# A change to a kernel

A Trainium2 kernel in Tile. Each change is traced through the code before it is run; then its result is given, and at the end why.

## The inputs

From the reference program:

~~~python
D_MODEL = 1024
BATCH = 1
SEQ = 2048
DEPTH = 2
N_A_LAYERS = DEPTH // 2
N_B_LAYERS = DEPTH - N_A_LAYERS
LRU_WIDTH = D_MODEL * 3 // 2
LRU_BLOCKS = 16
LRU_BLOCK_W = LRU_WIDTH // LRU_BLOCKS
CONV_WIDTH = 4
LRU_C = 8.0
N_Q_HEADS = 16
N_KV_HEADS = 2
GROUP = N_Q_HEADS // N_KV_HEADS
HEAD_DIM = 64
ATT_WIDTH = N_Q_HEADS * HEAD_DIM
WINDOW = 128
BLOCK = 128
EPS = 1e-6
kernel_name = "yoco_rglru_swa_sink_alibi_trunk"
_drawn_inputs = setup_inputs
def setup_inputs(seed: int = 0) -> dict:
    key = jax.random.key(seed)
    ks = jax.random.split(key, 20)
    nA, nB, R, D = N_A_LAYERS, N_B_LAYERS, LRU_WIDTH, D_MODEL
    f32 = jnp.float32
    nrm = lambda k, shape, s: jax.random.normal(k, shape, f32) * s
    x = jax.random.normal(ks[0], (BATCH, SEQ, D), f32)
    a_norm_g = 1.0 + nrm(ks[1], (nA, D), 0.02)
    a_w_in = nrm(ks[2], (nA, D, 2 * R), D ** -0.5)
    a_conv_w = nrm(ks[3], (nA, CONV_WIDTH, R), CONV_WIDTH ** -0.5)
    a_conv_b = nrm(ks[4], (nA, R), 0.01)
    a_gate_r_w = nrm(ks[5], (nA, LRU_BLOCKS, LRU_BLOCK_W, LRU_BLOCK_W), LRU_BLOCK_W ** -0.5)
    a_gate_r_b = nrm(ks[6], (nA, R), 0.01)
    a_gate_i_w = nrm(ks[7], (nA, LRU_BLOCKS, LRU_BLOCK_W, LRU_BLOCK_W), LRU_BLOCK_W ** -0.5)
    a_gate_i_b = nrm(ks[8], (nA, R), 0.01)
    a8 = jax.random.uniform(ks[9], (nA, R), f32, 0.9, 0.999)
    a0 = a8 ** (1.0 / LRU_C)
    a_lambda = jnp.log(a0) - jnp.log1p(-a0)
    a_w_out = nrm(ks[10], (nA, R, D), R ** -0.5)
    kv_norm_g = 1.0 + nrm(ks[11], (D,), 0.02)
    w_kv = nrm(ks[12], (D, 2 * N_KV_HEADS * HEAD_DIM), D ** -0.5)
    k_norm_g = 1.0 + nrm(ks[13], (HEAD_DIM,), 0.02)
    b_norm_g = 1.0 + nrm(ks[14], (nB, D), 0.02)
    b_w_in = nrm(ks[15], (nB, D, 2 * ATT_WIDTH), D ** -0.5)
    q_norm_g = 1.0 + nrm(ks[16], (nB, HEAD_DIM), 0.02)
    sinks = nrm(ks[17], (nB, N_Q_HEADS), 0.5)
    b_w_out = nrm(ks[18], (nB, ATT_WIDTH, D), ATT_WIDTH ** -0.5)
    return {"x": x, "a_norm_g": a_norm_g, "a_w_in": a_w_in, "a_conv_w": a_conv_w,
            "a_conv_b": a_conv_b, "a_gate_r_w": a_gate_r_w, "a_gate_r_b": a_gate_r_b,
            "a_gate_i_w": a_gate_i_w, "a_gate_i_b": a_gate_i_b, "a_lambda": a_lambda,
            "a_w_out": a_w_out, "kv_norm_g": kv_norm_g, "w_kv": w_kv, "k_norm_g": k_norm_g,
            "b_norm_g": b_norm_g, "b_w_in": b_w_in, "q_norm_g": q_norm_g, "sinks": sinks,
            "b_w_out": b_w_out}
def setup_inputs(seed=0):
    import zlib
    import numpy as np
    out = dict(_drawn_inputs(seed))
    spreads = {}
    factors = {'a_norm_g': 5.232,
     'a_gate_r_b': 8.0,
     'a_gate_i_b': 8.0,
     'kv_norm_g': 8.0,
     'k_norm_g': 8.0,
     'b_norm_g': 8.0,
     'q_norm_g': 8.0,
     'sinks': 64.0}
    for name, (base, spread) in spreads.items():
        noise = np.random.default_rng([zlib.crc32(name.encode()), seed]).standard_normal(out[name].shape)
        drawn = base * np.exp(spread * noise) if base else spread * noise
        out[name] = __import__('jax').numpy.asarray(drawn.astype(out[name].dtype))
    for name, factor in factors.items():
        out[name] = (out[name] * factor).astype(out[name].dtype)
    return out
~~~

## The kernel

This version passes the check below. Parts that the changes do not touch are left out, as marked.

~~~python
import math
from contextlib import ExitStack
import numpy as np
import concourse.bass as bass
import concourse.tile as tile
from concourse import mybir
from concourse.masks import make_identity
from concourse._compat import with_exitstack
F32 = mybir.dt.float32
F16 = mybir.dt.float16
I32 = mybir.dt.int32
U32 = mybir.dt.uint32
AF = mybir.ActivationFunctionType
ALU = mybir.AluOpType
AX = mybir.AxisListType
P = 128
S = 2048
D = 1024
R = 1536
NB = S // P
KD = D // P
KR = R // P
CH = 512
NCH = S // CH
NTRI = 4
HEADS = 16
HD = 64
EPS = 1e-6
GCOLS = 576
NEG = -3.0e38
LN2_15 = 15.0 * math.log(2.0)
DEBUG = ()
@with_exitstack
def trunk(ctx, tc, x, wA, gw, par, gains, woA, wkv, wB, woB, vec, alib, out, dbg=None):
    nc = tc.nc
    dbg = dbg or {}
    act, dve, pool, pe = nc.scalar, nc.vector, nc.gpsimd, nc.tensor
    cp = ctx.enter_context(tc.tile_pool(name="cp", bufs=1))
    dr = ctx.enter_context(tc.tile_pool(name="dr", bufs=1, space=bass.MemoryType.DRAM))
    psA = ExitStack()
    psum = [psA.enter_context(tc.tile_pool(name="psA", bufs=1, space=bass.MemoryType.PSUM))]
    id16 = cp.tile([P, P], F16, name="id16")
    make_identity(nc, id16)
    id32 = cp.tile([P, P], F32, name="id32")
    make_identity(nc, id32)
    ones = cp.tile([P, P], F32, name="ones")
    dve.memset(ones, 1.0)
    mhalf = cp.tile([P, HEADS], F32, name="mhalf")
    dve.memset(mhalf, -0.5)
    gain = cp.tile([P, 3 * KD], F32, name="gain")
    nc.sync.dma_start(gain, gains)
    gabs = cp.tile([P, 3 * KD], F32, name="gabs")
    dve.scalar_tensor_tensor(gabs, gain, -1.0, gain, ALU.mult, ALU.max)
    pr = cp.tile([P, KR, 8], F32, name="pr")
    nc.sync.dma_start(pr, par.rearrange("p (t c) -> p t c", c=8))
    yD = dr.tile([NB, P, KR, P], F32, name="yD")
    x1D = dr.tile([NB, P, D], F32, name="x1D")
    def pst(shape, dt, tag, name, bufs):
        return psum[0].tile(shape, dt, tag=tag, name=name, bufs=bufs)
    cnt = [0]
    def uniq(s):
        cnt[0] += 1
        return f"{s}_{cnt[0]}"
    def floor2(mx, n, tag, keep):
        tp = pst([n, P], F32, "tp", uniq("f2t"), 2)
        pe.transpose(tp, mx, id32)
        m1 = cp.tile([n, 1], F32, tag="f2m", name=uniq("f2m"), bufs=2)
        dve.tensor_reduce(m1, tp, AX.X, ALU.max)
        m2 = cp.tile([n, 1], F32, tag="f2n", name=uniq("f2n"), bufs=2)
        dve.tensor_scalar(m2, m1, 1e-30, None, ALU.max)
        m3 = cp.tile([n, 1], F32, tag="f2o", name=uniq("f2o"), bufs=2)
        dve.tensor_scalar(m3.bitcast(U32), m2.bitcast(U32), 0x7F800000, None, ALU.bitwise_and)
        dg = cp.tile([n, n], F32, tag="f2d", name=uniq("f2d"), bufs=2)
# ... lines 74 to 77 left out
    def col(name, n=1):
        return cp.tile([P, n], F32, tag=f"{name}{n}", name=uniq(name), bufs=2)
    def mm(o, lhsT, rhs, start, stop):
        pe.matmul(o, lhsT, rhs, start=start, stop=stop, skip_group_check=True)
    cabs = cp.tile([P, KR, 5], F32, name="cabs")
    dve.scalar_tensor_tensor(cabs, pr[:, :, 0:5], -1.0, pr[:, :, 0:5], ALU.mult, ALU.max)
    csum = cp.tile([P, KR], F32, name="csum")
    dve.tensor_reduce(csum, cabs[:, :, 0:4], AX.X, ALU.add)
    cmx = cp.tile([P, 2], F32, name="cmx")
    dve.tensor_reduce(cmx[:, 0:1], csum, AX.X, ALU.max)
    dve.tensor_reduce(cmx[:, 1:2], cabs[:, :, 4], AX.X, ALU.max)
    cb2 = cp.tile([P, 2], F32, name="cb2")
    floor2(cmx, 2, "c", cb2)
    nlam = cp.tile([P, KR], F32, name="nlam")
    lamv = pr[:, :, 7]
    dve.tensor_scalar(nlam, lamv, -1.0, None, ALU.mult)
    nal = cp.tile([P, KR], F32, name="nal")
    dve.tensor_tensor(nal, nlam, lamv, ALU.min)
    ee = cp.tile([P, KR], F32, name="ee")
    act.activation(ee, nal, AF.Exp)
    e2 = cp.tile([P, KR], F32, name="e2")
    dve.tensor_scalar(e2, ee, 2.0, None, ALU.add)
    e3 = cp.tile([P, KR], F32, name="e3")
    dve.reciprocal(e3, e2)
    sv = cp.tile([P, KR], F32, name="sv")
    dve.tensor_tensor(sv, ee, e3, ALU.mult)
    s2 = cp.tile([P, KR], F32, name="s2")
    dve.tensor_tensor(s2, sv, sv, ALU.mult)
    hn = cp.tile([P, KR], F32, name="hn")
# ... lines 107 to 111 left out
    sp = cp.tile([P, KR], F32, name="sp")
    dve.tensor_scalar(sp, nlam, 0.0, None, ALU.max)
    dve.scalar_tensor_tensor(sp, hn, 2.0, sp, ALU.mult, ALU.add)
    cneg = cp.tile([P, KR], F32, name="cneg")
    dve.tensor_scalar(cneg, sp, -8.0, None, ALU.mult)
    chalf = cp.tile([P, KR], F32, name="chalf")
    dve.tensor_scalar(chalf, sp, 4.0, None, ALU.mult)
    wp = ctx.enter_context(tc.tile_pool(name="wp", bufs=1))
    def wtile(name):
        return wp.tile([P, 2, 3072], F16, tag="W", name=name, bufs=4)
    def absmax_rows(src, nk, gcol, dest):
        a = col("amx", nk)
        dve.tensor_reduce(a, src, AX.X, ALU.max, apply_absolute_value=True)
        dve.tensor_tensor(a, a, gabs[:, gcol : gcol + nk], ALU.mult)
        dve.tensor_reduce(dest, a, AX.X, ALU.max)
    def split_rows(src, nk, gcol, inv, hi, lo):
        gs = col("gs", nk)
        dve.tensor_scalar(gs, gain[:, gcol : gcol + nk], inv, 16384.0, ALU.mult, ALU.mult)
        for k in range(nk):
            act.activation(hi[:, k], src[:, k], AF.Copy, scale=gs[:, k : k + 1])
            dve.scalar_tensor_tensor(lo[:, k], src[:, k], gs[:, k : k + 1], hi[:, k], ALU.mult, ALU.subtract)
    def split_flat(src, scale, hi, lo):
        act.activation(hi, src, AF.Copy, scale=scale)
        dve.scalar_tensor_tensor(lo, src, scale, hi, ALU.mult, ALU.subtract)
    def norm_block(pool_, xb, dest, tags, htags=("xhl", 1)):
        ss = col("ss")
        jk = pool_.tile([P, D], F32, tag=tags[0], name=uniq("jk"), bufs=tags[1])
        act.activation(jk, xb, AF.Square, accum_out=ss)
        var = col("var")
        dve.tensor_scalar(var, ss, 1.0 / D, EPS, ALU.mult, ALU.add)
        rs = col("rs")
        pool.tensor_tensor(rs, var, mhalf[:, 0:1], ALU.pow)
        r10 = col("r10")
        dve.tensor_scalar(r10, rs, 1024.0, None, ALU.mult)
        hl = pool_.tile([P, 2, D], F16, tag=htags[0], name=uniq("xhl"), bufs=htags[1])
        split_flat(xb, r10, hl[:, 0], hl[:, 1])
        transpose_to(hl, dest)
    def transpose_to(hl, dest):
        for w in range(2):
            tp = pst([P, KD, P], F16, "tp", uniq("xt"), 2)
            for k in range(KD):
                pe.transpose(tp[:, k], hl[:, w, k * P : (k + 1) * P], id16)
            if w == 0:
                act.copy(dest[:, w], tp)
            else:
                dve.tensor_copy(dest[:, w], tp)
    ymx = cp.tile([P, KR * NCH], F32, name="ymx")
    with tc.tile_pool(name="xn", bufs=1) as xp, tc.tile_pool(name="p1", bufs=1) as p1:
        xnT = [xp.tile([P, 2, KD, CH], F16, name=f"xnT{c}") for c in range(NCH)]
        def load_chunk(c):
            for b in range(CH // P):
                xb = p1.tile([P, D], F32, tag="st", name=uniq("xb"), bufs=3)
                nc.sync.dma_start(xb, x[c * CH + b * P : c * CH + (b + 1) * P, :])
                norm_block(p1, xb, xnT[c][:, :, :, b * P : (b + 1) * P], ("st", 3))
        def stage(g, part):
            st = []
            for h in range(2):
                t = p1.tile([P, 4, 384], F32, tag="st", name=uniq("st"), bufs=3)
                c0 = part * R + g * 384
                nc.sync.dma_start(
                    t, wA[:, c0 : c0 + 384].rearrange("(k p) c -> p k c", p=P)[:, 4 * h : 4 * h + 4]
                )
                st.append(t)
            return st
# ... lines 176 to 191 left out
        def prep_gates(g):
            st = p1.tile([P, 2 * GCOLS], F32, tag="st", name=uniq("gst"), bufs=3)
# ... lines 194 to 202 left out
            w = p1.tile([P, 2, 2, GCOLS], F16, tag="gw", name=uniq("gw"), bufs=2)
            split_flat(st, sc, w[:, 0].rearrange("p a b -> p (a b)"), w[:, 1].rearrange("p a b -> p (a b)"))
            return w, pw
        def prep(g):
# ... lines 207 to 222 left out
            cw = cp.tile([P, 3, 5], F32, tag="cwS", name=uniq("cwS"), bufs=2)
# ... lines 224 to 232 left out
        PASSES = ((0, 0), (0, 1), (1, 0))
        def proj(w, j, c, name):
            o = pst([P, CH], F32, "mm", name, 6)
            n = 0
            for wi, xi in PASSES:
                for k in range(KD):
                    mm(o, w[:, wi, k, j * P : (j + 1) * P], xnT[c][:, xi, k, :], n == 0, n == 3 * KD - 1)
                    n += 1
            return o
        uhist = xp.tile([P, KR, 3], F32, name="uhist")
        hlast = xp.tile([P, KR], F32, name="hlast")
        def unit(g, c, W):
            xs, hls = [], []
            for j in range(3):
                t = 3 * g + j
                o = proj(W["wx"], j, c, uniq("pu"))
                u = p1.tile([P, CH + 3], F32, tag="u", name=uniq("u"), bufs=3)
# ... lines 250 to 256 left out
                xc = p1.tile([P, CH], F32, tag="xc", name=uniq("xc"), bufs=4)
# ... lines 258 to 261 left out
                hl = p1.tile([P, 2, CH], F16, tag="hl", name=uniq("hl"), bufs=4)
# ... lines 263 to 267 left out
            for j in range(3):
                o = proj(W["wg"], j, c, uniq("pg"))
                gs = p1.tile([P, CH], F32, tag="gs", name=uniq("gs"), bufs=4)
# ... lines 271 to 274 left out
            for w in range(2):
# ... lines 276 to 287 left out
                for j in range(3):
                    t = 3 * g + j
                    v = p1.tile([P, CH], F32, tag="ri"[w], name=uniq("ri"), bufs=4)
# ... lines 291 to 294 left out
            for j in range(3):
                t = 3 * g + j
                q = p1.tile([P, CH], F32, tag="q", name=uniq("q"), bufs=3)
# ... lines 298 to 304 left out
            for j in range(3):
# ... lines 306 to 310 left out
                h = p1.tile([P, CH], F32, tag="h", name=uniq("h"), bufs=2)
# ... lines 312 to 324 left out
        W = prep(0)
        load_chunk(0)
        for g in range(NTRI):
# ... lines 328 to 333 left out
            if g + 1 < NTRI:
                W = Wn
        omx = cp.tile([P, KR], F32, name="omx")
        for k in range(KR):
            st = p1.tile([P, D], F32, tag="st", name=uniq("wst"), bufs=3)
# ... lines 339 to 342 left out
        pwo = cp.tile([P, 1], F32, name="pwo")
        floor2(om, 1, "w", pwo)
        iwo = cp.tile([P, 1], F32, name="iwo")
        dve.reciprocal(iwo, pwo)
        swo = cp.tile([P, 1], F32, name="swo")
        dve.tensor_scalar(swo, iwo, 16384.0, None, ALU.mult)
    bw = ctx.enter_context(tc.tile_pool(name="bw", bufs=1))
    wq = [bw.tile([P, 2, 2, 2 * D], F16, name=f"wq{i}") for i in range(4)]
    wk = bw.tile([P, 2, KD, 256], F16, name="wk")
    vecs = bw.tile([P, 144], F32, name="vecs")
    nc.sync.dma_start(vecs, vec)
    with tc.tile_pool(name="p2", bufs=1) as p2:
        wo = []
        for q4 in range(4):
            st = p2.tile([P, 3072], F32, tag="wst", name=uniq("wst"), bufs=2)
# ... lines 358 to 366 left out
        py = cp.tile([P, 1], F32, name="py")
        floor2(ym, 1, "w", py)
        iy = cp.tile([P, 1], F32, name="iy")
        dve.reciprocal(iy, py)
        sy = cp.tile([P, 1], F32, name="sy")
        dve.tensor_scalar(sy, iy, 16384.0, None, ALU.mult)
        cA = cp.tile([P, 1], F32, name="cA")
        dve.tensor_scalar(cA, py, pwo, 2.0**-28, ALU.mult, ALU.mult)
        def out_block(b):
            yb = p2.tile([P, KR * P], F32, tag="yb", name=uniq("yb"), bufs=2)
            nc.sync.dma_start(yb, yD[b].rearrange("p t n -> p (t n)"))
            xb = p2.tile([P, D], F32, tag="xb", name=uniq("xb"), bufs=2)
            nc.sync.dma_start(xb, x[b * P : (b + 1) * P, :])
            yh = p2.tile([P, 2, KR * P], F16, tag="yh", name=uniq("yh"), bufs=2)
# ... lines 381 to 399 left out
        def prep_rows(load, pieces, gcol, key):
# ... lines 401 to 406 left out
            pw = bw.tile([P, 1], F32, name=f"pw_{key}")
# ... lines 408 to 414 left out
        def load_kv(i, dst):
            st = p2.tile([P, KD, 256], F32, tag="bst", name=uniq("bst"), bufs=2)
            nc.sync.dma_start(st, wkv.rearrange("(k p) c -> p k c", p=P))
            return (st, KD, wk[:, 0], wk[:, 1]) if dst else (st, KD)
        def load_wB(half):
            def f(i, dst):
                st = p2.tile([P, 2, D], F32, tag="bst", name=uniq("bst"), bufs=2)
                nc.sync.dma_start(
                    st,
                    wB[2 * i * P : (2 * i + 2) * P, half * D : (half + 1) * D].rearrange("(k p) c -> p k c", p=P),
                )
                if not dst:
                    return st, 2
                v = wq[i][:, :, :, half * D : (half + 1) * D]
                return st, 2, v[:, 0], v[:, 1]
            return f
# ... lines 431 to 440 left out
        for i in range(4):
            st = p2.tile([P, 2048], F32, tag="bst", name=uniq("bst"), bufs=2)
# ... lines 443 to 449 left out
        pwb = bw.tile([P, 1], F32, name="pwb")
        floor2(m, 1, "w", pwb)
        iwb = bw.tile([P, 1], F32, name="iwb")
        dve.reciprocal(iwb, pwb)
        swb = bw.tile([P, 1], F32, name="swb")
# ... lines 455 to 458 left out
    psum[0] = ctx.enter_context(tc.tile_pool(name="psB", bufs=1, space=bass.MemoryType.PSUM))
    p3 = ctx.enter_context(tc.tile_pool(name="p3", bufs=1))
    wob = []
    for i in range(3):
        w = wtile(uniq("wob")).rearrange("p a (k c) -> p a k c", k=3)
        wob.append(w)
    for k in range(KD):
        st = p3.tile([P, D], F32, tag="f4", name=uniq("wst"), bufs=2)
        nc.sync.dma_start(st, woB[k * P : (k + 1) * P, :])
        split_flat(st, swb, wob[k // 3][:, 0, k % 3], wob[k // 3][:, 1, k % 3])
    gg = p3.tile([P, HD], F32, name="gg")
    dve.scalar_tensor_tensor(gg, vecs[:, 0:64], 0.125, vecs[:, 64:128], ALU.mult, ALU.mult)
    ggm = p3.tile([P, 1], F32, name="ggm")
    dve.tensor_reduce(ggm, gg, AX.X, ALU.max, apply_absolute_value=True)
    dve.tensor_scalar(ggm, ggm, 2.0**-20, None, ALU.max)
    pgg = p3.tile([P, 1], F32, name="pgg")
    dve.tensor_scalar(pgg.bitcast(U32), ggm.bitcast(U32), 0x7F800000, None, ALU.bitwise_and)
    igg = p3.tile([P, 1], F32, name="igg")
    dve.reciprocal(igg, pgg)
    gk = p3.tile([P, HD], F32, name="gk")
    dve.tensor_scalar(gk, gg, igg, 2048.0, ALU.mult, ALU.mult)
    ssc = p3.tile([P, 1], F32, name="ssc")
    dve.tensor_scalar(ssc, pgg, 2.0**-22, None, ALU.mult)
    iss = p3.tile([P, 1], F32, name="iss")
    dve.tensor_scalar(iss, igg, 2.0**22, None, ALU.mult)
    al = p3.tile([P, HEADS * P], F32, name="al")
    nc.sync.dma_start(al, alib)
    dve.tensor_scalar(al, al, iss, None, ALU.mult)
    tri = p3.tile([P, P], F32, name="tri")
    pool.affine_select(tri, ones, [[1, P]], ALU.is_gt, 0.0, base=0, channel_multiplier=-1)
    negt = p3.tile([P, P], F32, name="negt")
    dve.tensor_scalar(negt, tri, NEG, None, ALU.mult)
    mask = p3.tile([P, P], I32, name="mask")
    dve.tensor_copy(mask, tri)
    ones16 = p3.tile([P, 1], F32, name="ones16")
    dve.memset(ones16, 1.0)
    def eps_of(key, name):
        i = p3.tile([P, 1], F32, name=name + "i")
        dve.reciprocal(i, pB[key])
        e = p3.tile([P, 1], F32, name=name)
        dve.tensor_scalar(i, i, 2.0**24, None, ALU.mult)
        dve.tensor_tensor(e, i, i, ALU.mult)
        dve.tensor_scalar(e, e, EPS, None, ALU.mult)
        return e
    epsk = eps_of("kv", "epsk")
    epsq = eps_of("q", "epsq")
    gscB = p3.tile([P, 1], F32, name="gscB")
    dve.tensor_scalar(gscB, pB["g"], 2.0**-24, None, ALU.mult)
    cB = p3.tile([P, 1], F32, name="cB")
    dve.tensor_scalar(cB, pwb, pB["kv"], 2.0**-31, ALU.mult, ALU.mult)
    kT = [None] * (NB + 1)
    vs = [None] * (NB + 1)
    PASSES = ((0, 0), (0, 1), (1, 0))
    def proj3(xT, w, n0, n1, name, tag="mm", bufs=3):
        o = pst([P, n1 - n0], F32, tag, name, bufs)
        i = 0
        for xi, wi in PASSES:
            for k in range(KD):
                mm(o, xT[:, xi, k, :], w(wi, k)[:, n0:n1], i == 0, i == 3 * KD - 1)
                i += 1
        return o
    def qrow(wi, k):
        return wq[k // 2][:, wi, k % 2, :]
    def kvrow(wi, k):
        return wk[:, wi, k, :]
    st = {}
    def stage_a(b):
        d = {}
        st[b] = d
        xb = p3.tile([P, D], F32, tag="x1", name=uniq("x1"), bufs=2)
        nc.sync.dma_start(xb, x1D[b])
        d["x1"] = xb
        xT = p3.tile([P, 2, KD, P], F16, tag="T4", name=uniq("xT"), bufs=2)
        norm_block(p3, xb, xT, ("f4", 2), ("h4", 2))
        kv = proj3(xT, kvrow, 0, 256, uniq("pkv"))
        jk = p3.tile([P, D], F32, tag="f4", name=uniq("jk"), bufs=2)
        kss = col("kss", 2)
        for h in range(2):
            act.activation(jk[:, 0:64], kv[:, h * 64 : h * 64 + 64], AF.Square, accum_out=kss[:, h : h + 1])
        kva = col("kva", 2)
        dve.tensor_scalar(kva, kss, 1.0 / HD, epsk, ALU.mult, ALU.add)
        rk = col("rk", 2)
        pool.tensor_tensor(rk, kva, mhalf[:, 0:2], ALU.pow)
        kn = p3.tile([P, 2, HD], F32, tag="kn", name=uniq("kn"), bufs=1)
        kd = p3.tile([P, 2, 2, 2, HD], F16, tag="kd", name=uniq("kd"), bufs=1)
        for h in range(2):
            dve.scalar_tensor_tensor(kn[:, h], kv[:, h * 64 : h * 64 + 64], rk[:, h : h + 1], gk, ALU.mult, ALU.mult)
        for r in range(2):
            pool.tensor_copy(kd[:, :, 0, r], kn)
        for r in range(2):
            pool.tensor_tensor(kd[:, :, 1, r], kn, kd[:, :, 0, 0], ALU.subtract)
        kt = p3.tile([P, 2, 2, 2, P], F16, tag="kT", name=uniq("kT"), bufs=2)
        tp = pst([P, 4, P], F16, "tp", uniq("kt"), 2)
        for h in range(2):
            for w in range(2):
                pe.transpose(tp[:, 2 * h + w], kd[:, h, w].rearrange("p r d -> p (r d)"), id16)
        act.copy(kt[:, :, :, 1, :], tp.rearrange("p (h w) n -> p h w n", h=2))
        if b == 0:
            pool.memset(kt[:, :, :, 0, :], 0.0)
        else:
            pool.tensor_copy(kt[:, :, :, 0, :], st[b - 1]["kT"][:, :, :, 1, :])
        d["kT"] = kt
        v32 = p3.tile([P, 2, HD], F32, tag="v32", name=uniq("v32"), bufs=2)
        act.activation(v32, kv[:, 128:256].rearrange("p (h d) -> p h d", h=2), AF.Copy, scale=2.0**-21)
        vt = p3.tile([P, 2, 2, 2, HD], F16, tag="vt", name=uniq("vt"), bufs=2)
        pool.tensor_copy(vt[:, 0, :, 0], v32)
        pool.tensor_tensor(vt[:, 0, :, 1], v32, vt[:, 0, :, 0], ALU.subtract)
        vd = p3.tile([P, 2, HD], F32, tag="vd", name=uniq("vd"), bufs=1)
        if b == 0:
            pool.tensor_scalar(vd, v32, -1.0, None, ALU.mult)
        else:
            pool.tensor_tensor(vd, st[b - 1]["v32"], v32, ALU.subtract)
        pool.tensor_copy(vt[:, 1, :, 0], vd)
        pool.tensor_tensor(vt[:, 1, :, 1], vd, vt[:, 1, :, 0], ALU.subtract)
        d["v32"], d["vt"] = v32, vt
        qp = [proj3(xT, qrow, n * CH, n * CH + CH, uniq("pq")) for n in range(2)]
        qss = col("qss", HEADS)
        for n in range(2):
            act.activation(jk[:, n * CH : n * CH + CH], qp[n], AF.Square)
        dve.tensor_reduce(qss, jk.rearrange("p (h d) -> p h d", d=HD), AX.X, ALU.add)
        qva = col("qva", HEADS)
        dve.tensor_scalar(qva, qss, 1.0 / HD, epsq, ALU.mult, ALU.add)
        rq = col("rq", HEADS)
        pool.tensor_tensor(rq, qva, mhalf, ALU.pow)
        rq2 = col("rq2", HEADS)
        dve.tensor_scalar(rq2, rq, 2048.0, None, ALU.mult)
        qn = p3.tile([P, HEADS, HD], F32, tag="f4", name=uniq("qn"), bufs=2)
        for n in range(2):
            dve.tensor_tensor(
                qn[:, 8 * n : 8 * n + 8],
                qp[n].rearrange("p (h d) -> p h d", d=HD),
                rq2[:, 8 * n : 8 * n + 8].unsqueeze(2).to_broadcast([P, 8, HD]),
                ALU.mult,
            )
        qh = p3.tile([P, HEADS, 2, HD], F16, tag="h4", name=uniq("qh"), bufs=2)
        act.copy(qh[:, :, 0], qn)
        dve.tensor_tensor(qh[:, :, 1], qn, qh[:, :, 0], ALU.subtract)
        qT = p3.tile([P, HEADS, P], F16, tag="qT", name=uniq("qT"), bufs=2)
        for n in range(2):
            tp = pst([P, 8, P], F16, "tp", uniq("qt"), 2)
            for h in range(8):
                pe.transpose(tp[:, h], qh[:, 8 * n + h].rearrange("p r d -> p (r d)"), id16)
            (act.copy if n == 0 else dve.tensor_copy)(qT[:, 8 * n : 8 * n + 8], tp)
        d["qT"] = qT
        gp = [proj3(xT, qrow, D + n * CH, D + n * CH + CH, uniq("pg")) for n in range(2)]
        gs = p3.tile([P, D], F32, tag="gs", name=uniq("gs"), bufs=2)
        for n in range(2):
            sl = gs[:, n * CH : n * CH + CH]
            act.activation(sl, gp[n], AF.Sigmoid, scale=gscB)
            dve.scalar_tensor_tensor(sl, gp[n], gscB, sl, ALU.mult, ALU.mult)
        d["gs"] = gs
    def stage_b(b):
        d = st[b]
        qT, kt, vt = d["qT"], d["kT"], d["vt"]
        s = p3.tile([P, HEADS, P], F32, tag="s", name=uniq("s"), bufs=1)
        mr = col("mr", HEADS)
        for hp in range(8):
            o = pst([P, 2, 2 * P], F32, "s", uniq("s"), 2)
            for i in range(2):
                h = 2 * hp + i
                for w in range(2):
                    mm(o[:, i], qT[:, h], kt[:, h // 8, w].rearrange("p r n -> p (r n)"), w == 0, w == 1)
            sl = s[:, 2 * hp : 2 * hp + 2]
            act.copy(sl, o[:, :, P:])
# ... lines 623 to 625 left out
            for i in range(2):
                h = 2 * hp + i
                dve.tensor_tensor_reduce(
                    s[:, h], s[:, h], al[:, h * P : (h + 1) * P], 1.0, -3.4e38, ALU.add, ALU.max, mr[:, h : h + 1]
                )
        mt = col("mt", HEADS)
        dve.scalar_tensor_tensor(mt, mr, ssc, vecs[:, 128:144], ALU.mult, ALU.max)
        bi = col("bi", HEADS)
        dve.tensor_scalar(bi, mt, -1.0, LN2_15, ALU.mult, ALU.add)
        lsum = col("lsum", HEADS)
        p32 = s
        for h in range(HEADS):
            act.activation(
                p32[:, h], s[:, h], AF.Exp, bias=bi[:, h : h + 1], scale=ssc, accum_out=lsum[:, h : h + 1]
            )
        sk = col("sk", HEADS)
        dve.tensor_tensor(sk, vecs[:, 128:144], bi, ALU.add)
        act.activation(sk, sk, AF.Exp)
        dve.tensor_tensor(lsum, lsum, sk, ALU.add)
        rl = col("rl", HEADS)
        dve.reciprocal(rl, lsum)
        gs = d["gs"]
        gv = gs.rearrange("p (h d) -> p h d", d=HD)
        pool.tensor_tensor(gv, gv, rl.unsqueeze(2).to_broadcast([P, HEADS, HD]), ALU.mult)
        y = p3.tile([P, D], F32, tag="f4", name=uniq("y"), bufs=2)
        for n in range(2):
            hs = slice(8 * n, 8 * n + 8)
            wt = wtile(uniq("pp"))
            ph = wt[:, 0, 0:2048].rearrange("p (w h n) -> p w h n", w=2, h=8)
            pT = [
                wt[:, 0, 2048:3072].rearrange("p (h n) -> p h n", h=8),
                wt[:, 1, 0:1024].rearrange("p (h n) -> p h n", h=8),
            ]
            pU = [wt[:, 1, 1024 * (w + 1) : 1024 * (w + 2)].rearrange("p (h n) -> p h n", h=8) for w in range(2)]
            pool.tensor_copy(ph[:, 0], p32[:, hs])
            dve.tensor_tensor(ph[:, 1], p32[:, hs], ph[:, 0], ALU.subtract)
            for w in range(2):
                tp = pst([P, 8, P], F16, "tp", uniq("pt"), 2)
                for h in range(8):
                    pe.transpose(tp[:, h], ph[:, w, h], id16)
                (act.copy if w == 0 else dve.tensor_copy)(pT[w], tp)
                pool.affine_select(
                    pU[w], pT[w], [[0, 8], [-1, P]], ALU.is_gt, 0.0, base=0, channel_multiplier=1
                )
            for q4 in range(2):
                o = pst([P, 4, 2, HD], F32, "po", uniq("po"), 1)
                for i in range(4):
                    h = 4 * q4 + i
                    of = o[:, i].rearrange("p a d -> p (a d)")
                    mm(of, pT[0][:, h], vt[:, 0, n].rearrange("p a d -> p (a d)"), True, False)
                    mm(of, pU[0][:, h], vt[:, 1, n].rearrange("p a d -> p (a d)"), False, False)
                    mm(o[:, i, 0], pT[1][:, h], vt[:, 0, n, 0], False, False)
                    mm(o[:, i, 0], pU[1][:, h], vt[:, 1, n, 0], False, True)
                c0 = n * CH + q4 * 256
                yv = y[:, c0 : c0 + 256].rearrange("p (h d) -> p h d", d=HD)
                act.copy(yv, o[:, :, 1])
                dve.tensor_tensor(yv, yv, o[:, :, 0], ALU.add)
        dve.tensor_tensor(y, y, gs, ALU.mult)
        ya = col("ya")
        dve.tensor_reduce(ya, y, AX.X, ALU.max, apply_absolute_value=True)
        dve.tensor_scalar(ya, ya, 1e-30, None, ALU.max)
        pyb = col("pyb")
        dve.tensor_scalar(pyb.bitcast(U32), ya.bitcast(U32), 0x7F800000, None, ALU.bitwise_and)
        iyb = col("iyb")
        dve.reciprocal(iyb, pyb)
        syb = col("syb")
        dve.tensor_scalar(syb, iyb, 16384.0, None, ALU.mult)
        co = col("co")
        dve.tensor_tensor(co, pyb, cB, ALU.mult)
        yh = p3.tile([P, 2, D], F16, tag="h4", name=uniq("yhl"), bufs=2)
        split_flat(y, syb, yh[:, 0], yh[:, 1])
        yT = p3.tile([P, 2, KD, P], F16, tag="T4", name=uniq("yT"), bufs=2)
        transpose_to(yh, yT)
        for n in range(2):
            o = proj3(yT, lambda wi, k: wob[k // 3][:, wi, k % 3, :], n * CH, n * CH + CH, uniq("pf"))
            sl = d["x1"][:, n * CH : n * CH + CH]
            dve.scalar_tensor_tensor(sl, o, co, sl, ALU.mult, ALU.add)
        pool.dma_start(out[b * P : (b + 1) * P, :], d["x1"])
    for b in range(NB):
        stage_a(b)
        stage_b(b)
_OUTS = [((S, D), "float32")]
def _layout(inputs):
    f = lambda n: np.ascontiguousarray(np.asarray(inputs[n]), dtype=np.float32)
    wr, wi = f("a_gate_r_w")[0], f("a_gate_i_w")[0]
    gw = np.zeros((NTRI, P, 2, GCOLS), np.float32)
    for g in range(NTRI):
        for i, w in enumerate((wr, wi)):
            b = w[4 * g : 4 * g + 4]
            o = gw[g, :, i]
            o[0:96, 0:96] = b[0]
            o[96:128, 96:128] = b[1][0:32, 0:32]
            o[0:64, 128:192] = b[1][32:96, 32:96]
            o[64:128, 192:256] = b[2][0:64, 0:64]
            o[0:32, 256:288] = b[2][64:96, 64:96]
            o[32:128, 288:384] = b[3]
            o[0:64, 384:416] = b[1][32:96, 0:32]
            o[96:128, 416:480] = b[1][0:32, 32:96]
            o[0:32, 480:544] = b[2][64:96, 0:64]
            o[64:128, 544:576] = b[2][0:64, 64:96]
    par = np.zeros((P, KR, 8), np.float32)
    par[:, :, 0:4] = f("a_conv_w")[0].reshape(4, KR, P).transpose(2, 1, 0)
    for c, n in ((4, "a_conv_b"), (5, "a_gate_r_b"), (6, "a_gate_i_b"), (7, "a_lambda")):
        par[:, :, c] = f(n)[0].reshape(KR, P).T
    gains = np.concatenate(
        [g.reshape(KD, P).T for g in (f("a_norm_g")[0], f("kv_norm_g"), f("b_norm_g")[0])], axis=1
    )
    vec = np.broadcast_to(
        np.concatenate([f("q_norm_g")[0], f("k_norm_g"), f("sinks")[0]])[None, :], (P, 144)
    )
    slopes = np.exp2(-8.0 * np.arange(1, HEADS + 1, dtype=np.float32) / HEADS).astype(np.float32)
    q, j = np.arange(P)[:, None], np.arange(P)[None, :]
    dist = np.where(j <= q, q - j, q - j + P).astype(np.float32)
    alib = -slopes[None, :, None] * dist[:, None, :]
    return {
        "x": f("x")[0],
        "wA": f("a_w_in")[0],
        "gw": gw.reshape(NTRI, P, 2 * GCOLS),
        "par": par.reshape(P, KR * 8),
        "gains": gains,
        "woA": f("a_w_out")[0],
        "wkv": f("w_kv"),
        "wB": f("b_w_in")[0],
        "woB": f("b_w_out")[0],
        "vec": vec,
        "alib": alib.reshape(P, HEADS * P).astype(np.float32),
    }
def kernel(**inputs):
# ... lines 754 to 757 left out
    for name, a in _layout(inputs).items():
        a = np.ascontiguousarray(a)
        arrays[f"in_{name}_dram"] = a
        args.append(
            nc.dram_tensor(f"in_{name}_dram", a.shape, mybir.dt.from_np(a.dtype), kind="ExternalInput").ap()
        )
    for i, (shape, dtype) in enumerate(_OUTS):
        dt = mybir.dt.from_np(np.dtype(dtype))
        args.append(nc.dram_tensor(f"out_{i}_dram", shape, dt, kind="ExternalOutput").ap())
# ... lines 767 to 771 left out
~~~

## The check

Each version is built for the chip and then run in the instruction-level simulator with its race detector on. The run must end, and the outputs must be finite and agree with the reference within bounds. A version can fail by a data race, a semaphore race, a deadlock, NaN or inf, wrong values, a read of memory that it has not written, or a refusal by the build. The simulator fills memory that was never written with NaN and refuses most reads of bytes that still belong to an earlier tile. Tile gives a tile its slot at its first write; tiles of one tag take their slots in the order in which the code first writes them, while other ready work may be reordered; a deadlock over slots is found when the kernel is built.

## Change 1, to the kernel above

~~~diff
--- before.py
+++ after.py
@@ -8,6 +8,7 @@
 from concourse._compat import with_exitstack
 F32 = mybir.dt.float32
 F16 = mybir.dt.float16
+BF16 = mybir.dt.bfloat16
 I32 = mybir.dt.int32
 U32 = mybir.dt.uint32
 AF = mybir.ActivationFunctionType
@@ -28,6 +29,7 @@
 EPS = 1e-6
 GCOLS = 576
 NEG = -3.0e38
+GAP_QK, GAP_SOFT, GAP_PT, GAP_CUT, GAP_Y = 900.0, 3000.0, 1500.0, 1500.0, 4000.0
 LN2_15 = 15.0 * math.log(2.0)
 DEBUG = ()
 @with_exitstack
@@ -133,18 +135,19 @@
     def split_flat(src, scale, hi, lo):
         act.activation(hi, src, AF.Copy, scale=scale)
         dve.scalar_tensor_tensor(lo, src, scale, hi, ALU.mult, ALU.subtract)
-    def norm_block(pool_, xb, dest, tags, htags=("xhl", 1)):
-        ss = col("ss")
-        jk = pool_.tile([P, D], F32, tag=tags[0], name=uniq("jk"), bufs=tags[1])
-        act.activation(jk, xb, AF.Square, accum_out=ss)
+    def rstd10(ss):
         var = col("var")
         dve.tensor_scalar(var, ss, 1.0 / D, EPS, ALU.mult, ALU.add)
         rs = col("rs")
         pool.tensor_tensor(rs, var, mhalf[:, 0:1], ALU.pow)
         r10 = col("r10")
         dve.tensor_scalar(r10, rs, 1024.0, None, ALU.mult)
-        hl = pool_.tile([P, 2, D], F16, tag=htags[0], name=uniq("xhl"), bufs=htags[1])
-        split_flat(xb, r10, hl[:, 0], hl[:, 1])
+        return r10
+    def norm_block(pool_, xb, dest):
+        ss = col("ss")
+        hl = pool_.tile([P, 2, D], F16, tag="xhl", name=uniq("xhl"), bufs=1)
+        act.activation(hl[:, 1].bitcast(BF16), xb, AF.Square, accum_out=ss)
+        split_flat(xb, rstd10(ss), hl[:, 0], hl[:, 1])
         transpose_to(hl, dest)
     def transpose_to(hl, dest):
         for w in range(2):
@@ -162,7 +165,7 @@
             for b in range(CH // P):
                 xb = p1.tile([P, D], F32, tag="st", name=uniq("xb"), bufs=3)
                 nc.sync.dma_start(xb, x[c * CH + b * P : c * CH + (b + 1) * P, :])
-                norm_block(p1, xb, xnT[c][:, :, :, b * P : (b + 1) * P], ("st", 3))
+                norm_block(p1, xb, xnT[c][:, :, :, b * P : (b + 1) * P])
         def stage(g, part):
             st = []
             for h in range(2):
@@ -462,10 +465,11 @@
     for i in range(3):
         w = wtile(uniq("wob")).rearrange("p a (k c) -> p a k c", k=3)
         wob.append(w)
-    for k in range(KD):
-        st = p3.tile([P, D], F32, tag="f4", name=uniq("wst"), bufs=2)
-        nc.sync.dma_start(st, woB[k * P : (k + 1) * P, :])
-        split_flat(st, swb, wob[k // 3][:, 0, k % 3], wob[k // 3][:, 1, k % 3])
+    def prep_out():
+        for k in range(KD):
+            st = p3.tile([P, D], F32, tag="y", name=uniq("wst"), bufs=1)
+            nc.sync.dma_start(st, woB[k * P : (k + 1) * P, :])
+            split_flat(st, swb, wob[k // 3][:, 0, k % 3], wob[k // 3][:, 1, k % 3])
     gg = p3.tile([P, HD], F32, name="gg")
     dve.scalar_tensor_tensor(gg, vecs[:, 0:64], 0.125, vecs[:, 64:128], ALU.mult, ALU.mult)
     ggm = p3.tile([P, 1], F32, name="ggm")
@@ -506,40 +510,51 @@
     dve.tensor_scalar(gscB, pB["g"], 2.0**-24, None, ALU.mult)
     cB = p3.tile([P, 1], F32, name="cB")
     dve.tensor_scalar(cB, pwb, pB["kv"], 2.0**-31, ALU.mult, ALU.mult)
-    kT = [None] * (NB + 1)
-    vs = [None] * (NB + 1)
-    PASSES = ((0, 0), (0, 1), (1, 0))
-    def proj3(xT, w, n0, n1, name, tag="mm", bufs=3):
-        o = pst([P, n1 - n0], F32, tag, name, bufs)
+    st = [dict() for _ in range(NB)]
+    yhl = wob[2][:, :, 2, :]
+    def proj3(o, xT, w, n0, n1):
         i = 0
         for xi, wi in PASSES:
             for k in range(KD):
                 mm(o, xT[:, xi, k, :], w(wi, k)[:, n0:n1], i == 0, i == 3 * KD - 1)
                 i += 1
-        return o
+                if i % 4 == 0:
+                    yield 4 * (n1 - n0) / 2.4
     def qrow(wi, k):
         return wq[k // 2][:, wi, k % 2, :]
     def kvrow(wi, k):
         return wk[:, wi, k, :]
-    st = {}
-    def stage_a(b):
-        d = {}
-        st[b] = d
-        xb = p3.tile([P, D], F32, tag="x1", name=uniq("x1"), bufs=2)
+    def orow(wi, k):
+        return wob[k // 3][:, wi, k % 3, :]
+    def fetch(b):
+        xb = p3.tile([P, D], F32, tag="x1", name=uniq("x1"), bufs=3)
         nc.sync.dma_start(xb, x1D[b])
-        d["x1"] = xb
-        xT = p3.tile([P, 2, KD, P], F16, tag="T4", name=uniq("xT"), bufs=2)
-        norm_block(p3, xb, xT, ("f4", 2), ("h4", 2))
-        kv = proj3(xT, kvrow, 0, 256, uniq("pkv"))
-        jk = p3.tile([P, D], F32, tag="f4", name=uniq("jk"), bufs=2)
+        st[b]["x1"] = xb
+    def norm_a(b):
+        ss = col("ss")
+        hl = p3.tile([P, 2, D], F16, tag="xhl", name=uniq("xhl"), bufs=1)
+        xb = st[b]["x1"]
+        act.activation(hl[:, 1].bitcast(BF16), xb, AF.Square, accum_out=ss)
+        r10 = rstd10(ss)
+        split_flat(xb, r10, hl[:, 0], hl[:, 1])
+        st[b]["hl"] = hl
+    def norm_b(b):
+        xT = p3.tile([P, 2, KD, P], F16, tag="xT", name=uniq("xT"), bufs=1)
+        transpose_to(st[b]["hl"], xT)
+        st[b]["xT"] = xT
+    def project(b):
+        d = st[b]
+        xT = d["xT"]
+        kv = pst([P, 256], F32, "mm", uniq("pkv"), 3)
+        yield from proj3(kv, xT, kvrow, 0, 256)
+        kn = p3.tile([P, 2, HD], F32, tag="kn", name=uniq("kn"), bufs=1)
         kss = col("kss", 2)
         for h in range(2):
-            act.activation(jk[:, 0:64], kv[:, h * 64 : h * 64 + 64], AF.Square, accum_out=kss[:, h : h + 1])
+            act.activation(kn[:, h], kv[:, h * 64 : h * 64 + 64], AF.Square, accum_out=kss[:, h : h + 1])
         kva = col("kva", 2)
         dve.tensor_scalar(kva, kss, 1.0 / HD, epsk, ALU.mult, ALU.add)
         rk = col("rk", 2)
         pool.tensor_tensor(rk, kva, mhalf[:, 0:2], ALU.pow)
-        kn = p3.tile([P, 2, HD], F32, tag="kn", name=uniq("kn"), bufs=1)
         kd = p3.tile([P, 2, 2, 2, HD], F16, tag="kd", name=uniq("kd"), bufs=1)
         for h in range(2):
             dve.scalar_tensor_tensor(kn[:, h], kv[:, h * 64 : h * 64 + 64], rk[:, h : h + 1], gk, ALU.mult, ALU.mult)
@@ -547,17 +562,7 @@
             pool.tensor_copy(kd[:, :, 0, r], kn)
         for r in range(2):
             pool.tensor_tensor(kd[:, :, 1, r], kn, kd[:, :, 0, 0], ALU.subtract)
-        kt = p3.tile([P, 2, 2, 2, P], F16, tag="kT", name=uniq("kT"), bufs=2)
-        tp = pst([P, 4, P], F16, "tp", uniq("kt"), 2)
-        for h in range(2):
-            for w in range(2):
-                pe.transpose(tp[:, 2 * h + w], kd[:, h, w].rearrange("p r d -> p (r d)"), id16)
-        act.copy(kt[:, :, :, 1, :], tp.rearrange("p (h w) n -> p h w n", h=2))
-        if b == 0:
-            pool.memset(kt[:, :, :, 0, :], 0.0)
-        else:
-            pool.tensor_copy(kt[:, :, :, 0, :], st[b - 1]["kT"][:, :, :, 1, :])
-        d["kT"] = kt
+        d["kd"] = kd
         v32 = p3.tile([P, 2, HD], F32, tag="v32", name=uniq("v32"), bufs=2)
         act.activation(v32, kv[:, 128:256].rearrange("p (h d) -> p h d", h=2), AF.Copy, scale=2.0**-21)
         vt = p3.tile([P, 2, 2, 2, HD], F16, tag="vt", name=uniq("vt"), bufs=2)
@@ -571,18 +576,21 @@
         pool.tensor_copy(vt[:, 1, :, 0], vd)
         pool.tensor_tensor(vt[:, 1, :, 1], vd, vt[:, 1, :, 0], ALU.subtract)
         d["v32"], d["vt"] = v32, vt
-        qp = [proj3(xT, qrow, n * CH, n * CH + CH, uniq("pq")) for n in range(2)]
+        qn = p3.tile([P, HEADS, HD], F32, tag="qn", name=uniq("qn"), bufs=1)
+        qp = []
+        for n in range(2):
+            o = pst([P, CH], F32, "mm", uniq("pq"), 3)
+            yield from proj3(o, xT, qrow, n * CH, n * CH + CH)
+            act.activation(qn[:, 8 * n : 8 * n + 8].rearrange("p h d -> p (h d)"), o, AF.Square)
+            qp.append(o)
         qss = col("qss", HEADS)
-        for n in range(2):
-            act.activation(jk[:, n * CH : n * CH + CH], qp[n], AF.Square)
-        dve.tensor_reduce(qss, jk.rearrange("p (h d) -> p h d", d=HD), AX.X, ALU.add)
+        dve.tensor_reduce(qss, qn, AX.X, ALU.add)
         qva = col("qva", HEADS)
         dve.tensor_scalar(qva, qss, 1.0 / HD, epsq, ALU.mult, ALU.add)
         rq = col("rq", HEADS)
         pool.tensor_tensor(rq, qva, mhalf, ALU.pow)
         rq2 = col("rq2", HEADS)
         dve.tensor_scalar(rq2, rq, 2048.0, None, ALU.mult)
-        qn = p3.tile([P, HEADS, HD], F32, tag="f4", name=uniq("qn"), bufs=2)
         for n in range(2):
             dve.tensor_tensor(
                 qn[:, 8 * n : 8 * n + 8],
@@ -590,28 +598,105 @@
                 rq2[:, 8 * n : 8 * n + 8].unsqueeze(2).to_broadcast([P, 8, HD]),
                 ALU.mult,
             )
-        qh = p3.tile([P, HEADS, 2, HD], F16, tag="h4", name=uniq("qh"), bufs=2)
+        qh = p3.tile([P, HEADS, 2, HD], F16, tag="qh", name=uniq("qh"), bufs=1)
         act.copy(qh[:, :, 0], qn)
         dve.tensor_tensor(qh[:, :, 1], qn, qh[:, :, 0], ALU.subtract)
-        qT = p3.tile([P, HEADS, P], F16, tag="qT", name=uniq("qT"), bufs=2)
+        d["qh"] = qh
+        gs = p3.tile([P, D], F32, tag="gs", name=uniq("gs"), bufs=2)
+        for n in range(2):
+            o = pst([P, CH], F32, "mm", uniq("pg"), 3)
+            yield from proj3(o, xT, qrow, D + n * CH, D + n * CH + CH)
+            sl = gs[:, n * CH : n * CH + CH]
+            act.activation(sl, o, AF.Sigmoid, scale=gscB)
+            dve.scalar_tensor_tensor(sl, o, gscB, sl, ALU.mult, ALU.mult)
+        d["gs"] = gs
+    def turn_k(b):
+        d = st[b]
+        kt = p3.tile([P, 2, 2, 2, P], F16, tag="kT", name=uniq("kT"), bufs=2)
+        tp = pst([P, 4, P], F16, "tp", uniq("kt"), 2)
+        for h in range(2):
+            for w in range(2):
+                pe.transpose(tp[:, 2 * h + w], d["kd"][:, h, w].rearrange("p r d -> p (r d)"), id16)
+        act.copy(kt[:, :, :, 1, :], tp.rearrange("p (h w) n -> p h w n", h=2))
+        if b == 0:
+            pool.memset(kt[:, :, :, 0, :], 0.0)
+        else:
+            pool.tensor_copy(kt[:, :, :, 0, :], st[b - 1]["kT"][:, :, :, 1, :])
+        d["kT"] = kt
+    def turn_q(b):
+        d = st[b]
+        qT = p3.tile([P, HEADS, P], F16, tag="qT", name=uniq("qT"), bufs=1)
         for n in range(2):
             tp = pst([P, 8, P], F16, "tp", uniq("qt"), 2)
             for h in range(8):
-                pe.transpose(tp[:, h], qh[:, 8 * n + h].rearrange("p r d -> p (r d)"), id16)
+                pe.transpose(tp[:, h], d["qh"][:, 8 * n + h].rearrange("p r d -> p (r d)"), id16)
             (act.copy if n == 0 else dve.tensor_copy)(qT[:, 8 * n : 8 * n + 8], tp)
         d["qT"] = qT
-        gp = [proj3(xT, qrow, D + n * CH, D + n * CH + CH, uniq("pg")) for n in range(2)]
-        gs = p3.tile([P, D], F32, tag="gs", name=uniq("gs"), bufs=2)
-        for n in range(2):
-            sl = gs[:, n * CH : n * CH + CH]
-            act.activation(sl, gp[n], AF.Sigmoid, scale=gscB)
-            dve.scalar_tensor_tensor(sl, gp[n], gscB, sl, ALU.mult, ALU.mult)
-        d["gs"] = gs
-    def stage_b(b):
+    def attend(b):
         d = st[b]
-        qT, kt, vt = d["qT"], d["kT"], d["vt"]
+        qT, kt, vt, gs = d["qT"], d["kT"], d["vt"], d["gs"]
         s = p3.tile([P, HEADS, P], F32, tag="s", name=uniq("s"), bufs=1)
+        rl = col("rl", HEADS)
+        lsum = col("lsum", HEADS)
         mr = col("mr", HEADS)
+        mt = col("mt", HEADS)
+        bi = col("bi", HEADS)
+        sk = col("sk", HEADS)
+        parts = []
+        y = p3.tile([P, D], F32, tag="y", name=uniq("y"), bufs=1)
+        gv = gs.rearrange("p (h d) -> p h d", d=HD)
+        def soft(n):
+            hs = slice(8 * n, 8 * n + 8)
+            dve.scalar_tensor_tensor(mt[:, hs], mr[:, hs], ssc, vecs[:, 128 + 8 * n : 136 + 8 * n], ALU.mult, ALU.max)
+            dve.tensor_scalar(bi[:, hs], mt[:, hs], -1.0, LN2_15, ALU.mult, ALU.add)
+            dve.tensor_tensor(sk[:, hs], vecs[:, 128 + 8 * n : 136 + 8 * n], bi[:, hs], ALU.add)
+            for h in range(8 * n, 8 * n + 8):
+                act.activation(
+                    s[:, h], s[:, h], AF.Exp, bias=bi[:, h : h + 1], scale=ssc, accum_out=lsum[:, h : h + 1]
+                )
+            act.activation(sk[:, hs], sk[:, hs], AF.Exp)
+            dve.tensor_tensor(lsum[:, hs], lsum[:, hs], sk[:, hs], ALU.add)
+            dve.reciprocal(rl[:, hs], lsum[:, hs])
+            pool.tensor_tensor(gv[:, hs], gv[:, hs], rl[:, hs].unsqueeze(2).to_broadcast([P, 8, HD]), ALU.mult)
+        def cut(n):
+            hs = slice(8 * n, 8 * n + 8)
+            wt = wtile(uniq("pp"))
+            ph = wt[:, 0, 0:2048].rearrange("p (w h n) -> p w h n", w=2, h=8)
+            pT = [
+                wt[:, 0, 2048:3072].rearrange("p (h n) -> p h n", h=8),
+                wt[:, 1, 0:1024].rearrange("p (h n) -> p h n", h=8),
+            ]
+            pU = [wt[:, 1, 1024 * (w + 1) : 1024 * (w + 2)].rearrange("p (h n) -> p h n", h=8) for w in range(2)]
+            pool.tensor_copy(ph[:, 0], s[:, hs])
+            dve.tensor_tensor(ph[:, 1], s[:, hs], ph[:, 0], ALU.subtract)
+            return ph, pT, pU
+        def turn(n, ph, pT, pU):
+            for w in range(2):
+                tp = pst([P, 8, P], F16, "tp", uniq("pt"), 2)
+                for h in range(8):
+                    pe.transpose(tp[:, h], ph[:, w, h], id16)
+                (act.copy if w == 0 else dve.tensor_copy)(pT[w], tp)
+                pool.affine_select(
+                    pU[w], pT[w], [[0, 8], [-1, P]], ALU.is_gt, 0.0, base=0, channel_multiplier=1
+                )
+                if w == 0:
+                    yield 500
+        def weigh(n, pT, pU):
+            for q4 in range(2):
+                o = pst([P, 4, 2, HD], F32, "po", uniq("po"), 1)
+                for i in range(4):
+                    h = 4 * q4 + i
+                    of = o[:, i].rearrange("p a d -> p (a d)")
+                    mm(of, pT[0][:, h], vt[:, 0, n].rearrange("p a d -> p (a d)"), True, False)
+                    mm(of, pU[0][:, h], vt[:, 1, n].rearrange("p a d -> p (a d)"), False, False)
+                    mm(o[:, i, 0], pT[1][:, h], vt[:, 0, n, 0], False, False)
+                    mm(o[:, i, 0], pU[1][:, h], vt[:, 1, n, 0], False, True)
+                c0 = n * CH + q4 * 256
+                yv = y[:, c0 : c0 + 256].rearrange("p (h d) -> p h d", d=HD)
+                act.copy(yv, o[:, :, 1])
+                dve.tensor_tensor(yv, yv, o[:, :, 0], ALU.add)
+                if q4 == 0:
+                    yield 800
         for hp in range(8):
             o = pst([P, 2, 2 * P], F32, "s", uniq("s"), 2)
             for i in range(2):
@@ -628,58 +713,20 @@
                 dve.tensor_tensor_reduce(
                     s[:, h], s[:, h], al[:, h * P : (h + 1) * P], 1.0, -3.4e38, ALU.add, ALU.max, mr[:, h : h + 1]
                 )
-        mt = col("mt", HEADS)
-        dve.scalar_tensor_tensor(mt, mr, ssc, vecs[:, 128:144], ALU.mult, ALU.max)
-        bi = col("bi", HEADS)
-        dve.tensor_scalar(bi, mt, -1.0, LN2_15, ALU.mult, ALU.add)
-        lsum = col("lsum", HEADS)
-        p32 = s
-        for h in range(HEADS):
-            act.activation(
-                p32[:, h], s[:, h], AF.Exp, bias=bi[:, h : h + 1], scale=ssc, accum_out=lsum[:, h : h + 1]
-            )
-        sk = col("sk", HEADS)
-        dve.tensor_tensor(sk, vecs[:, 128:144], bi, ALU.add)
-        act.activation(sk, sk, AF.Exp)
-        dve.tensor_tensor(lsum, lsum, sk, ALU.add)
-        rl = col("rl", HEADS)
-        dve.reciprocal(rl, lsum)
-        gs = d["gs"]
-        gv = gs.rearrange("p (h d) -> p h d", d=HD)
-        pool.tensor_tensor(gv, gv, rl.unsqueeze(2).to_broadcast([P, HEADS, HD]), ALU.mult)
-        y = p3.tile([P, D], F32, tag="f4", name=uniq("y"), bufs=2)
-        for n in range(2):
-            hs = slice(8 * n, 8 * n + 8)
-            wt = wtile(uniq("pp"))
-            ph = wt[:, 0, 0:2048].rearrange("p (w h n) -> p w h n", w=2, h=8)
-            pT = [
-                wt[:, 0, 2048:3072].rearrange("p (h n) -> p h n", h=8),
-                wt[:, 1, 0:1024].rearrange("p (h n) -> p h n", h=8),
-            ]
-            pU = [wt[:, 1, 1024 * (w + 1) : 1024 * (w + 2)].rearrange("p (h n) -> p h n", h=8) for w in range(2)]
-            pool.tensor_copy(ph[:, 0], p32[:, hs])
-            dve.tensor_tensor(ph[:, 1], p32[:, hs], ph[:, 0], ALU.subtract)
-            for w in range(2):
-                tp = pst([P, 8, P], F16, "tp", uniq("pt"), 2)
-                for h in range(8):
-                    pe.transpose(tp[:, h], ph[:, w, h], id16)
-                (act.copy if w == 0 else dve.tensor_copy)(pT[w], tp)
-                pool.affine_select(
-                    pU[w], pT[w], [[0, 8], [-1, P]], ALU.is_gt, 0.0, base=0, channel_multiplier=1
-                )
-            for q4 in range(2):
-                o = pst([P, 4, 2, HD], F32, "po", uniq("po"), 1)
-                for i in range(4):
-                    h = 4 * q4 + i
-                    of = o[:, i].rearrange("p a d -> p (a d)")
-                    mm(of, pT[0][:, h], vt[:, 0, n].rearrange("p a d -> p (a d)"), True, False)
-                    mm(of, pU[0][:, h], vt[:, 1, n].rearrange("p a d -> p (a d)"), False, False)
-                    mm(o[:, i, 0], pT[1][:, h], vt[:, 0, n, 0], False, False)
-                    mm(o[:, i, 0], pU[1][:, h], vt[:, 1, n, 0], False, True)
-                c0 = n * CH + q4 * 256
-                yv = y[:, c0 : c0 + 256].rearrange("p (h d) -> p h d", d=HD)
-                act.copy(yv, o[:, :, 1])
-                dve.tensor_tensor(yv, yv, o[:, :, 0], ALU.add)
+            yield GAP_QK
+            if hp == 3:
+                soft(0)
+                c0 = cut(0)
+        soft(1)
+        yield GAP_SOFT
+        yield from turn(0, *c0)
+        yield GAP_PT
+        yield from weigh(0, *c0[1:])
+        c1 = cut(1)
+        yield GAP_CUT
+        yield from turn(1, *c1)
+        yield GAP_PT
+        yield from weigh(1, *c1[1:])
         dve.tensor_tensor(y, y, gs, ALU.mult)
         ya = col("ya")
         dve.tensor_reduce(ya, y, AX.X, ALU.max, apply_absolute_value=True)
@@ -692,18 +739,61 @@
         dve.tensor_scalar(syb, iyb, 16384.0, None, ALU.mult)
         co = col("co")
         dve.tensor_tensor(co, pyb, cB, ALU.mult)
-        yh = p3.tile([P, 2, D], F16, tag="h4", name=uniq("yhl"), bufs=2)
-        split_flat(y, syb, yh[:, 0], yh[:, 1])
-        yT = p3.tile([P, 2, KD, P], F16, tag="T4", name=uniq("yT"), bufs=2)
-        transpose_to(yh, yT)
+        split_flat(y, syb, yhl[:, 0], yhl[:, 1])
+        d["co"] = co
+        yield GAP_Y
+    def finish(b):
+        d = st[b]
+        yT = p3.tile([P, 2, KD, P], F16, tag="yT", name=uniq("yT"), bufs=1)
+        transpose_to(yhl, yT)
+        yield 600
         for n in range(2):
-            o = proj3(yT, lambda wi, k: wob[k // 3][:, wi, k % 3, :], n * CH, n * CH + CH, uniq("pf"))
+            o = pst([P, CH], F32, "mm", uniq("pf"), 3)
+            for _ in proj3(o, yT, orow, n * CH, n * CH + CH):
+                pass
             sl = d["x1"][:, n * CH : n * CH + CH]
-            dve.scalar_tensor_tensor(sl, o, co, sl, ALU.mult, ALU.add)
+            dve.scalar_tensor_tensor(sl, o, d["co"], sl, ALU.mult, ALU.add)
+            yield 0
         pool.dma_start(out[b * P : (b + 1) * P, :], d["x1"])
+    def drain(g):
+        for _ in g or ():
+            pass
+    def weave(main, fill):
+        debt = 0.0
+        for gap in main:
+            debt += gap
+            while fill is not None and debt > 0:
+                t = next(fill, None)
+                if t is None:
+                    fill = None
+                else:
+                    debt -= t
+        drain(fill)
+    fetch(0)
+    fetch(1)
+    norm_a(0)
+    norm_b(0)
+    norm_a(1)
+    drain(project(0))
+    norm_b(1)
+    turn_k(0)
+    turn_q(0)
+    prep_out()
     for b in range(NB):
-        stage_a(b)
-        stage_b(b)
+        if b + 2 < NB:
+            fetch(b + 2)
+        weave(attend(b), project(b + 1) if b + 1 < NB else None)
+        f = finish(b)
+        next(f)
+        if b + 2 < NB:
+            norm_a(b + 2)
+        next(f)
+        if b + 1 < NB:
+            turn_k(b + 1)
+            turn_q(b + 1)
+        if b + 2 < NB:
+            norm_b(b + 2)
+        drain(f)
 _OUTS = [((S, D), "float32")]
 def _layout(inputs):
     f = lambda n: np.ascontiguousarray(np.asarray(inputs[n]), dtype=np.float32)
~~~

### Trace

1. The diff in order.
   - `BF16` and the `GAP_*` numbers: constants only.
   - `rstd10` split out. `norm_block` drops its `jk` tile (tag "st") and squares into `hl[:, 1].bitcast(BF16)`. `load_chunk` call shortened.
   - `prep_out`: woB staging moves from tag "f4"/2 to "y"/1 and becomes a function.
   - `st` becomes a list of dicts; `yhl = wob[2][:, :, 2, :]`; `proj3` becomes a generator; the second `PASSES` is removed.
   - `fetch` (x1, 3 bufs), `norm_a` (xhl, 1), `norm_b` (xT, 1), `project` (qn, qh, 1 each), `turn_k`, `turn_q` (qT, 1).
   - `attend` (s, y; halves `soft`, `cut`, `turn`, `weigh`), `finish` (yT, 1), `drain`, `weave`, and a new driver.

2. Is `PASSES` still bound? The phase-1 `PASSES = ((0, 0), (0, 1), (1, 0))` sits in a `with` body of the same function, so the name survives with an equal value. In `finish`, `orow(wi, k)` replaces the lambda with the same index. Nested functions that assign `st` have their own local; the new functions read the trunk-level list.

3. Square into a BF16 view. `hl` is F16 [P,2,1024]; the view has equal width, and ScalarE may write SBUF. The F32 `ss` receives the sum; the Trainium skill's page on activation tables says the accumulator adds the fp32 results, so the narrow output does not enter. BF16 has fp32's exponent range, so a large square does not overflow. The junk is then overwritten by `lo` in `split_flat`, a tracked write-after-write, before `transpose_to` reads it. Both halves of `hl` are written before the transposes.

4. Phase-1 slots. Removing `jk` takes one "st" tile per block away and adds none. Each `hl` waits for the previous block's transposes, which depend only on that block. No new cycle arises.

5. Is `yhl` free memory? Each wob tile holds k=3 rows of 1024; `prep_out` with k=0..7 fills `wob[k // 3][.., k % 3]`: wob[2] gets rows 0 and 1 (k=6,7). Row 2 would be k=8, never written and never read by `orow`. Shape [P,2,1024] suits `transpose_to`. `split_flat(y, syb, yhl[:, 0], yhl[:, 1])` precedes its read in `finish(b)`, and the next write in `attend(b+1)` is a tracked write after read.

6. Tag W, 4 slots. The wob tiles are first written in `prep_out` (k=0,3,6), ahead of any `cut`. That leaves one slot for "pp". `cut(0)` takes it in attend at hp==3; `cut(1)` is written after `weigh(0)`, whose matmuls are the last readers of c0. `cut(0)` of b+1 follows `weigh(1)` of b. Nothing needed to release the slot comes after its next owner's first write.

7. Single-buffer tags, run by hand.
   - xhl: norm_a(0), norm_b(0) reads, norm_a(1), norm_b(1) reads, then norm_a(2) in trip 0, norm_b(2) at its end. Alternates through trip 13, which makes block 15.
   - xT: norm_b(0), project(0) reads all, norm_b(1), project(1) in trip 0 is drained by `weave`, then norm_b(2).
   - kd, qh: project(b+1) writes them during attend(b), after turn_k(b) and turn_q(b) read the old ones; for b=0 those calls precede the loop.
   - qT: turn_q(b+1) comes after attend(b)'s score matmuls.
   - y: eight staging tiles in `prep_out`, each read by its own split; then y(0), last read by `split_flat` in attend(0), before y(1).
   - yT: read by both `proj3` calls of finish(b), drained before finish(b+1).

   Every next first write follows the last reader in code order.

8. Multi-buffer tags. At trip b, x1 holds b, b+1, b+2; `fetch(b+2)` reuses x1(b-1), whose last reader, the `out` DMA, was issued when trip b-1 drained `f`. gs(b+1) takes gs(b-1), finished in attend(b-1). vt likewise. v32(b+1) takes v32(b-1), read last in project(b). kT(b+1) reads kT(b) and takes kT(b-1), last read by turn_k(b). co is used in the same trip.

9. PSUM. Tags: mm 3, tp 2, s 2, po 1, each at most 2 KiB (tp 8×128×2 = 2048; s 2×256×4 = 2048; po 4×2×64×4 = 2048). That is 8 banks. Could mm jam? kv's readers are traced before the pq tiles; qp0 and qp1 are held until the `qn` multiplies, also traced before pg0. pg0 takes kv's slot, pg1 takes qp0's. pf comes after the project drain. No cycle.

10. Interleaving inside an accumulation group. `proj3` now yields every 4 matmuls, so attend's starts fall between. Per the Trainium skill's PSUM page a start clears bits only in its own bank and quadrants; mm, s, po and tp tiles live in different banks. In `weigh` the only yield is after a whole `po` tile, so its per-head order stays: start, then three adds, before the next head's start.

11. SBUF size in p3. Removed: f4 8, h4 8, T4 8, x1 8, qT 8 = 40 KiB. Added: y 4, x1 12, xhl 4, xT 4, qn 4, qh 4, qT 4, yT 4 = 40 KiB. The `col` names and widths are unchanged. The total does not grow.

12. Halved softmax. `soft(0)` runs after hp 3, when heads 0..7 of `s` and `mr` exist; `soft(1)` after hp 7. Sinks are `vecs[:, 128 + 8n : 136 + 8n]`, 8 wide. `bi`, `sk`, `lsum`, `rl` halves are all written before their reads. `cut(0)` reads `s[:, 0:8]` after the Exp, while later trips write `s[:, 8:]`. Pool scales both halves of `gv` before `y*gs`. Three lines in the score loop are left out; they are unchanged, and `b`, `s`, `sl`, `o` keep their names there.

13. Scratch reuse in `project`. `kn` takes the squares, then the normalised keys: ScalarE write, VectorE overwrite, tracked. `qn` takes both squared halves of 512, the reduce over [P,16,64] reads them, and then the VectorE multiplies overwrite. `qss` is F32. Pool operands are all SBUF; no GpSimd access to PSUM was added.

14. Generators. `proj3` yields 6 positive costs of 24/4; `weave` stops at None and drains. The last trip passes None, and `drain` iterates `()`. `finish` yields 600, 0, 0; two `next` calls then `drain` reach the DMA. For b=15 no fetch, norm or turn runs, so no index leaves range.

15. Forecast: no fault found. The riskiest new access is the `yhl` overlay on wob[2], closed by `range(KD)` with `k % 3`, which leaves row 2 unused; next is the BF16 scratch, closed by `split_flat` overwriting it. The arithmetic is otherwise the same, so the version is expected to pass; the remaining doubt is the builder's handling of the bitcast slice and of slots under the new order.

Verdict before the run: it passes the check (chance of passing: 87 in 100).

### Result

The version passed the check.

## Why change 1 passed

A near version was refused by the build:

~~~text
ValueError: Not enough space for pool "p1" with 91.09375 kb per partition, max_allocated=0 in MemoryType.SB. There was 88.28125 kb per partition left
  Pool allocated at kernel.py:162
  line 858, in kernel: trunk(tc, *args)
~~~

From that version to this one:

~~~diff
--- before.py
+++ after.py
@@ -146,5 +146,5 @@
     def norm_block(pool_, xb, dest):
         ss = col("ss")
-        hl = pool_.tile([P, 2, D], F16, tag="xhl", name=uniq("xhl"), bufs=2)
+        hl = pool_.tile([P, 2, D], F16, tag="xhl", name=uniq("xhl"), bufs=1)
         act.activation(hl[:, 1].bitcast(BF16), xb, AF.Square, accum_out=ss)
         split_flat(xb, rstd10(ss), hl[:, 0], hl[:, 1])
~~~

The margin that the message gives is in phase 1. Dropping `jk` from `norm_block` leaves `norm_block` with one tile of its own in p1: `hl = pool_.tile([P, 2, D], F16, tag="xhl", name=uniq("xhl"), bufs=1)`. Its size per partition is 2 x 1024 x 2 bytes = 4096 bytes, 4 KiB. The near version differs only by `bufs=2` there, one more 4 KiB slot. The message gives pool "p1" 91.09375 KiB against 88.28125 KiB left, 2.8125 KiB too much. With one buffer the same pool is 87.09375 KiB, which leaves 1.1875 KiB. The rule comes from the message: a pool must fit in what is left.

One buffer also has to be correct. The square goes into `hl[:, 1].bitcast(BF16)` only as scratch; `split_flat(xb, rstd10(ss), hl[:, 0], hl[:, 1])` overwrites both halves before `transpose_to(hl, dest)` reads them. "st" keeps 3 buffers, so removing `jk` frees no space in p1.

In phase 3 the tags that change sum to 40 KiB before and after, and `yhl = wob[2][:, :, 2, :]` uses a row that `range(KD)` with `k % 3` never fills.

The trace in hindsight. The forecast was right. Step 3 decided the scratch write and steps 5 to 8 the slots. Recounted: f4, h4, T4, x1 and qT give 40 KiB removed in step 11 and the eight new entries 40 KiB added; PSUM 3 + 2 + 2 + 1 = 8 banks; W 3 + 1 = 4 slots; 24 / 4 = 6 yields.

A gap: step 11 sums only p3. Step 4 treats p1 by slots and gives no size, though the margin there was 1.1875 KiB; its "adds none" does imply no growth. Step 12 leaned on three left-out lines of the score loop, which the diff does not touch. The result settles step 15's doubt about the bitcast slice and the slot order for the build and the simulator; a chip is not run.

To carry over. When a change moves scratch into another tile of a pool, add up the largest tile's bytes times `bufs` over all of the pool's tags and compare the sum with what is left for the pool, then check that the scratch is overwritten before the tile's real reader.
